# A change to a kernel

A Trainium2 kernel in raw Bass. Each change is traced through the code before it is run; then its result is given, and at the end why.

## The inputs

From the reference program:

~~~python
D_MODEL = 1024
BATCH = 1
SEQ = 128
DEPTH = 2
DEC_BATCH = 1
DEC_SEQ = 256
PAST_LEN = 128
GRID_W = 64
Q_BLOCK = 128
RET_CHUNK = 128
ROPE_BASE = 10000.0
EPS = 1e-6
MLA_HEADS = 8
MLA_NOPE = 64
MLA_ROPE = 32
MLA_V = 64
MLA_Q_LORA = 384
MLA_KV_LORA = 256
GQA_HEADS = 8
GQA_KV_HEADS = 2
GQA_HD = 64
RET_HEADS = 4
RET_DK = 64
RET_DV = 128
DIFF_HEADS = 4
DIFF_D = 64
DIFF_DV = 128
N_BRANCH = 4
BRANCH_W = 512
N_EXPERTS = 32
TOP_K = 4
N_GROUPS = 4
TOPK_GROUPS = 2
EXPERT_FF = 256
SHARED_FF = 256
ROUTE_SCALE = 2.5
IN_COLS = (MLA_Q_LORA + MLA_KV_LORA + MLA_ROPE
           + (GQA_HEADS + 2 * GQA_KV_HEADS) * GQA_HD
           + RET_HEADS * (2 * RET_DK + 2 * RET_DV)
           + DIFF_HEADS * (4 * DIFF_D + DIFF_DV)
           + N_BRANCH * D_MODEL)
kernel_name = "hybrid_diffusion_prefix_trunk_step"
~~~

The reference program's inputs, by name, type and shape:

~~~text
x_prompt: float32 [1, 128, 1024]
x_sample: float32 [1, 256, 1024]
cache_mla_ckv: float32 [1, 2, 128, 256]
cache_mla_kpe: float32 [1, 2, 128, 32]
cache_gqa_k: float32 [1, 2, 128, 2, 64]
cache_gqa_v: float32 [1, 2, 128, 2, 64]
cache_diff_k: float32 [1, 2, 128, 4, 2, 64]
cache_diff_v: float32 [1, 2, 128, 4, 128]
state_ret: float32 [1, 2, 2, 4, 64, 128]
c: float32 [1, 1024]
c_ctx: float32 [1024]
w_mod: float32 [2, 1024, 6144]
b_mod: float32 [2, 6144]
g_pre1: float32 [2, 1024]
g_post1: float32 [2, 1024]
g_pre2: float32 [2, 1024]
g_post2: float32 [2, 1024]
w_in: float32 [2, 1024, 8608]
g_mla_q: float32 [2, 384]
w_mla_uq: float32 [2, 384, 768]
g_mla_kv: float32 [2, 256]
w_mla_ukv: float32 [2, 256, 1024]
g_gqa_q: float32 [2, 64]
g_gqa_k: float32 [2, 64]
ret_decay: float32 [2, 2, 4]
g_ret: float32 [2, 512]
diff_lambda: float32 [2, 4, 64]
g_diff: float32 [2, 128]
w_br: float32 [2, 4, 512, 1024]
w_out: float32 [2, 1024, 1024]
w_router: float32 [2, 1024, 32]
b_router: float32 [2, 32]
w_exp_gu: float32 [2, 32, 1024, 512]
w_exp_down: float32 [2, 32, 256, 1024]
w_sh_gu: float32 [2, 1024, 512]
w_sh_down: float32 [2, 256, 1024]
~~~

## The kernel

This version passes the check below. Parts that the changes do not touch are left out, as marked.

~~~python
import math
from contextlib import ExitStack
import numpy as np
import concourse.bass as bass
from concourse import mybir
P = 128
D = 1024
KD = D // P
T = 3
DEPTH = 2
F32 = mybir.dt.float32
U32 = mybir.dt.uint32
ALU = mybir.AluOpType
ACT = mybir.ActivationFunctionType
AX = mybir.AxisListType.X
EPS = 1e-6
C = 512
Q_LORA, KV_LORA, M_ROPE, M_NOPE, M_V, M_HEADS = 384, 256, 32, 64, 64, 8
M_HD = M_NOPE + M_ROPE
HALF = M_HEADS // 2
HD, G_HEADS, G_KV = 64, 8, 2
R_HEADS, R_DK, R_DV = 4, 64, 128
F_HEADS, F_DV = 4, 128
# ... lines 24 to 28 left out
SEG = {}
_at = 0
for _name, _n in (("cq", Q_LORA), ("ckv", KV_LORA + M_ROPE), ("gq", G_HEADS * HD), ("gkv", 2 * G_KV * HD),
                  ("rqk", 2 * R_HEADS * R_DK), ("rv", R_HEADS * R_DV), ("rg", R_HEADS * R_DV),
                  ("dq", F_HEADS * 2 * HD), ("dk", F_HEADS * 2 * HD), ("dv", F_HEADS * F_DV)):
    SEG[_name] = (_at, _n)
    _at += _n
ZC = _at
SEGS = list(SEG)
Z_CQ, Z_CKV, Z_KPE = 0, Q_LORA, Q_LORA + KV_LORA
Z_GQ, Z_GK = SEG["gq"][0], SEG["gkv"][0]
Z_GV = Z_GK + G_KV * HD
Z_RQ = SEG["rqk"][0]
Z_RK = Z_RQ + R_HEADS * R_DK
Z_RV, Z_RG = SEG["rv"][0], SEG["rg"][0]
Z_DQ, Z_DK, Z_DV = SEG["dq"][0], SEG["dk"][0], SEG["dv"][0]
OUT_COLS = [Z_CQ, Z_GQ, Z_RQ, Z_DQ]
Z_MERGED = Z_RV
Z_M = Z_DQ
GAIN = {}
_at = 0
for _name, _n in (("q", Q_LORA), ("kv", KV_LORA), ("gq", HD), ("gk", HD), ("ret", R_HEADS * R_DV), ("diff", F_DV)):
    GAIN[_name] = slice(_at, _at + _n)
    _at += _n
GAINS = _at
K_ID, K_DF, K_DB, K_MF, K_MB, K_C64 = 0, 128, 256, 384, 512, 640
K_S64, K_C32, K_S32, K_POS, K_IOTA, K_N = 768, 896, 960, 1024, 1028, 1060
RANK_COLS = NE * NE
def constants():
# ... lines 58 to 65 left out
    for d, at_c, at_s in ((64, K_C64, K_S64), (32, K_C32, K_S32)):
# ... lines 67 to 70 left out
        for a, pos in enumerate((n // 64, n % 64)):
# ... lines 72 to 78 left out
    k[:, K_POS:K_POS + 4] = np.stack([p + 1, P - p, P - 1 - p, p], 1)
# ... lines 80 to 86 left out
class PsumJobs:
    def __init__(self):
        self.number, self.taker, self.rank, self.banks, self.before = {}, {}, {}, {}, {}
        self.taken = {"act": 0, "dve": 0}
        self.last = {}
    def add(self, key, taker, bank=None):
        assert key not in self.number
# ... lines 94 to 96 left out
        self.rank[key] = self.taken[taker]
        self.banks[key] = self.number[key] % 8 if bank is None else bank
        self.before[key] = self.last.get(self.banks[key])
# ... lines 100 to 102 left out
    def bank(self, key):
        return self.banks[key]
# ... lines 105 to 211 left out
STEP = (("xt0", "act"), ("xt1", "dve"), ("gu", "dve"), ("aT", "act"), ("y0", "act"), ("y1", "dve"))
TURN_JOBS, TURN_TAKEN = 2 * len(STEP), 6
JOBS = plan_jobs()
# ... lines 215 to 230 left out
def trunk(nc, a):
    J = JOBS
    with ExitStack() as ctx:
        def sb(name, n, parts=P):
            return ctx.enter_context(nc.sbuf_tensor(name, [parts, n], F32))
        const = sb("const", K_N)
        x = sb("x", T * D)
        hT = sb("hT", KD * T * P)
        zf = sb("zf", 13824)
        W = sb("W", SLOTS * SLOT)
        silT = sb("silT", KD * 2)
        gains = sb("gains", GAINS)
# ... lines 243 to 247 left out
        lamv = sb("lamv", 8)
        rdec = sb("rdec", 8)
        small = sb("small", 64)
        mu = sb("mu", 12)
        rrec = sb("rrec", 8)
        stat = sb("stat", 36)
        rs = sb("rs", 36)
        dec = sb("dec", 32)
# ... lines 256 to 259 left out
        kT = sb("kT", 2 * 4 * 4 * P)
# ... lines 261 to 269 left out
        c_dv = sb("c_dv", F_HEADS * F_DV)
        state0 = sb("state0", R_HEADS * R_DV)
        kdup = sb("kdup", 4 * G_KV * 2 * HD)
        rtmp = sb("rtmp", (G_HEADS + G_KV) * HD)
        psum = ctx.enter_context(nc.psum_tensor("psum", [P, 8, C], F32))
        names = ["psum_filled", "act_emptied", "dve_emptied", "params_in", "bmod_in",
                 "x_squared", "var_ready", "head_rs", "earlier_in", "root_ready", "xn_ready", "modT_ready",
                 "gp_ready", "dve_link", "act_link", "pool_link", "cq_ready", "ckv_ready",
                 "gqa_ready", "kdup_ready", "diff_roped", "qm_roped", "km_ready", "max_ready",
# ... lines 279 to 285 stand in the diff
        sems = [nc.alloc_semaphore(n) for n in names + landed_names]
        S = dict(zip(names + landed_names, sems))
        const_in = nc.alloc_semaphore("const_in")
        silc_in = nc.alloc_semaphore("silc_in")
# ... lines 290 to 293 left out
        def cview(at, n):
            return const[:, at:at + n]
# ... lines 296 to 308 left out
        kTv = kT[:, :].rearrange("p (s b n) -> p s b n", s=2, b=4)
        rsv = rs[:, :].rearrange("p (t n) -> p t n", t=T)
        statv = stat[:, :].rearrange("p (t n) -> p t n", t=T)
        kdv = kdup[:, :].rearrange("p (t k c d) -> p t k c d", t=4, k=G_KV, c=2)
        cqT = kT[:, 2048:2048 + 3 * T * P].rearrange("p (k n) -> p k n", k=3)
        ckvT = qT[:, 1536:1536 + 2 * 4 * P].rearrange("p (k n) -> p k n", k=2)
        qfb = vm[:, 0:T * R_HEADS * 2 * R_DK].rearrange("p (t h f d) -> p t h f d", t=T, h=R_HEADS, f=2)
        kfb = km[:, :].rearrange("p (t h f d) -> p t h f d", t=T, h=R_HEADS, f=2)
        qfbT = kTv[:, 0].rearrange("p b n -> p (b n)")[:, 0:4 * T * P].rearrange("p (h n) -> p h n", h=4)
        state1 = kTv[:, 0].rearrange("p b n -> p (b n)")[:, 1536:2048].rearrange("p (h v) -> p h v", h=R_HEADS)
        state2 = vm[:, 1536:2048].rearrange("p (h v) -> p h v", h=R_HEADS)
        state0v = state0[:, :].rearrange("p (h v) -> p h v", h=R_HEADS)
        state_ctx = c_dk
        mask = kdup[:, 0:512].rearrange("p (h n) -> p h n", h=R_HEADS)
        AT = [r.rearrange("p (h n) -> p h n", h=R_HEADS) for r in (PTb[:, 0:512], Pb[:, 0:512], Pb[:, 512:1024])]
        maskb = kdup[:, 512:1024].rearrange("p (h n) -> p h n", h=R_HEADS)
# ... lines 325 to 329 left out
        merged = z[:, :, Z_MERGED:Z_MERGED + D]
# ... lines 331 to 352 left out
        before = earlier.rearrange("p (i j) -> p i j", i=NE)
# ... lines 354 to 370 left out
        def bank(key, n=C, parts=slice(0, P)):
            return psum[parts, J.bank(key), 0:n]
# ... lines 373 to 380 left out
        def in_turn(turn, e, name):
            order = [(i, n) for i in range(2) for n, _ in STEP]
            at = order.index((e, name))
            taker = dict(STEP)[name]
            rank = sum(dict(STEP)[n] == taker for _, n in order[:at + 1])
# ... lines 386 to 389 left out
        def job_emptied(turn, e, name, less=0):
            _, sem, n = in_turn(turn, e, name)
# ... lines 392 to 400 left out
            def link(ins):
                n[0] += 1
                ins.then_inc(sem, 1)
                eng.wait_ge(sem, n[0])
# ... lines 405 to 437 left out
        def out_cols(g, h, t):
            if g in ("ma", "mb"):
                h = h + (HALF if g == "mb" else 0)
                return z[:, t, Z_CQ + M_V * h:Z_CQ + M_V * (h + 1)]
            if g == "g":
                return z[:, t, Z_GQ + HD * h:Z_GQ + HD * (h + 1)]
            return z[:, t, Z_DQ + F_DV * h:Z_DQ + F_DV * (h + 1)]
        with nc.Block() as block:
            @block.sync
            def _(sp):
                sp.dma_start(const[:, :], a["consts"]).then_inc(const_in, 16)
# ... lines 449 to 454 left out
            def _(act):
# ... lines 456 to 459 left out
                act.dma_start(a["y_slots"].rearrange("(p i) n -> p i n", i=NT)[:, NE:, :],
                              vm[:, None, 0:D].to_broadcast([P, NT - NE, D])).then_inc(zeros_out, 16)
            @block.vector
            def _(dve):
                nc.vector.memset(vm[:, 0:D], 0.0).then_inc(zeros_ready, 1)
        with nc.Fori(0, DEPTH) as l:
            with nc.Block() as block:
                @block.sync
                def _(sp):
                    def source(key):
# ... lines 470 to 472 left out
                        if kind == "z":
                            at, n = SEG[key[1]]
                            return rows(a["w_in"], l)[:, at:at + n], KD, n
                        if kind == "gl":
                            at = ZC + key[1] * D + key[2] * C
# ... lines 478 to 535 left out
                def _(pool):
# ... lines 537 to 543 left out
                    for n, at in enumerate((2 * D, 5 * D)):
                        pool.dma_start(a["gate_rows"][n], modrow[:, at:at + D]).then_inc(S["gates_out"], 16)
# ... lines 546 to 549 left out
                    pool.dma_start(row("diff_k"), z[:, 0, Z_DK:Z_DK + 512]).then_inc(S["cache_out"], 16)
# ... lines 551 to 554 left out
                    link(nc.gpsimd.tensor_tensor(qk, qk, rsv[:, :, 2:2 + heads, None].to_broadcast([P, T, heads, HD]), ALU.mult))
                    for g, h0, h1 in (("gq", 0, G_HEADS), ("gk", G_HEADS, heads)):
                        gain = gains[:, None, None, GAIN[g]].to_broadcast([P, T, h1 - h0, HD])
# ... lines 558 to 561 left out
                    for t in (1, 2):
                        link(rope(nc.gpsimd, link, t, qk[:, t], rtmp[:, :], heads, HD, K_C64, K_S64))
# ... lines 564 to 570 left out
                    for t in (1, 2):
                        for at in (Z_DQ, Z_DK):
                            ins = rope(nc.gpsimd, link, t, z[:, t, at:at + 512].rearrange("p (h d) -> p h d", d=HD), rtmp[:, :],
                                       2 * F_HEADS, HD, K_C64, K_S64)
                            if (t, at) != (2, Z_DK):
                                link(ins)
                    ins.then_inc(S["diff_roped"], 1)
                    pool.wait_ge(*emptied(("KV", 0)))
                    for r in range(2):
# ... lines 580 to 585 stand in the diff
                        pool.dma_start(gpost, spread(rows(a["g_post1" if n == 0 else "g_post2"], l))).then_inc(S["gates_in"], 16)
                    pool.wait_ge(*filled(("R", T - 1)))
                    nc.gpsimd.memset(ones, 1.0).then_inc(S["ones_ready"], 1)
                    pool.wait_ge(*filled(("mgT", 0)))
# ... lines 590 to 629 left out
                def _(act):
# ... lines 631 to 634 left out
                    for n, name in enumerate(("g_pre1", "g_pre2")):
                        dma(gpre[:, n * KD:(n + 1) * KD], rows(a[name], l).rearrange("(k p) -> p k", p=P), scattered=True)
                    for g, name in (("q", "g_mla_q"), ("kv", "g_mla_kv"), ("gq", "g_gqa_q"), ("gk", "g_gqa_k"),
                                    ("ret", "g_ret"), ("diff", "g_diff")):
                        dma(gains[:, GAIN[g]], spread(rows(a[name], l)))
                    dma(lamp[:, :], spread(rows(a["diff_lambda"], l).rearrange("a b -> (a b)")))
                    dma(lamv[:, 6:8], rows(a["lam_init"], l))
# ... lines 642 to 653 left out
                    def square_rows(v, junk_rows, sem):
                        for t in range(T):
                            nc.scalar.activation(junk_rows[:, t], v[:, t], ACT.Square,
                                                 accum_out=stat[:, t:t + 1]).then_inc(S[sem], 1)
                    def root(n, site):
                        act.wait_ge(S["var_ready"], site + 1)
                        nc.scalar.activation(rs[:, 0:n], stat[:, 0:n], ACT.Sqrt).then_inc(S["root_ready"], 1)
                    square_rows(xv, junk, "x_squared")
                    root(T, 0)
                    def modulated(name, n):
                        for k in range(KD):
                            act.wait_ge(*filled((name, k)))
                            for v, cols in ((0, slice(0, P)), (1, slice(P, T * P))):
                                ins = nc.scalar.activation(hTv[:, k, cols], psum[:, J.bank((name, k)), cols], ACT.Identity,
                                                           scale=modTv[:, 2 * n + 1, k, v:v + 1], bias=modTv[:, 2 * n, k, v:v + 1])
# ... lines 669 to 674 stand in the diff
                        for t in range(T):
# ... lines 676 to 697 stand in the diff
                            if i < len(m):
                                key = m[i]
                                n = P * len(keys_of(key[2]))
# ... lines 701 to 703 left out
                                if i >= 4:
                                    act.wait_ge(*emptied(("O",) + m[i - 4]))
                                nc.scalar.activation(Pb[:, (i % 3) * 384:(i % 3) * 384 + n], bank(("S",) + key, n), ACT.Exp,
                                                     bias=nmax[:, i % 4:i % 4 + 1], scale=1.0,
                                                     accum_out=rsum[:, i % 4:i % 4 + 1]).then_inc(S["act_emptied"], 1)
                            if 2 <= i < len(m) + 2 and J.taker[("PT",) + m[i - 2]] == "act":
                                empty_turned(i - 2, m)
                    def empty_turned(i, m):
# ... lines 712 to 714 left out
                        if i >= 2:
                            act.wait_ge(*filled(("O",) + m[i - 2]))
                        nc.scalar.activation(PTb[:, (i % 2) * 384:(i % 2) * 384 + n], bank(key, n),
                                             ACT.Copy).then_inc(S["act_emptied"], 1)
                    for c, g in enumerate(("ma", "mb")):
                        for t in range(T):
# ... lines 721 to 723 left out
                            nc.scalar.activation(qmv[:, t], bank(("qm", c, t), 384).rearrange("p (h d) -> p h d", h=HALF),
                                                 ACT.Copy).then_inc(S["act_emptied"], 1)
                        for h in range(HALF):
# ... lines 727 to 729 left out
                            nc.scalar.activation(qTv[0:M_HD, c, h, :], bank(("mqT", c, h), 384, slice(0, M_HD)), ACT.Copy,
                                                 scale=M_HD ** -0.5).then_inc(S["act_emptied"], 1)
                        softmax_maps(g)
                    for b in range(4):
                        act.wait_ge(*filled(("gqT", b)))
                        nc.scalar.activation(qTv[:, 0, b, :], bank(("gqT", b), 384), ACT.Copy,
                                             scale=HD ** -0.5).then_inc(S["act_emptied"], 1)
                    softmax_maps("g")
                    act.wait_ge(*filled(("gkT", 1)))
                    for h in range(R_HEADS):
                        nc.scalar.activation(mask[:, h], cview(K_DF, P), ACT.Exp, scale=small[:, 32 + h:33 + h])
                        ins = nc.scalar.activation(maskb[:, h], cview(K_DB, P), ACT.Exp, scale=small[:, 36 + h:37 + h])
                    ins.then_inc(S["masks_raw"], 1)
                    for b in range(4):
                        act.wait_ge(*filled(("dqT", b)))
                        nc.scalar.activation(qTv[:, 1, b, :], bank(("dqT", b), 384), ACT.Copy,
                                             scale=HD ** -0.5).then_inc(S["act_emptied"], 1)
                    m = MAPS["d"]
                    for i in range(len(m) + 2):
                        if i < len(m):
                            n = P * len(keys_of(m[i][2]))
                            for w in range(2):
# ... lines 752 to 758 left out
                                nc.scalar.activation(Pb[:, s * 384:s * 384 + n], bank((("S1", "S2")[w],) + m[i], n), ACT.Exp,
                                                     bias=nmax[:, r:r + 1], scale=1.0,
                                                     accum_out=rsum[:, r:r + 1]).then_inc(S["act_emptied"], 1)
                        if 1 <= i < len(m) + 1:
                            empty_turned(i - 1, m)
# ... lines 764 to 770 stand in the diff
                    for b in range(2):
                        act.wait_ge(*filled(("rkT", b)))
                        nc.scalar.activation(qTv[:, 0, 2 + b, :], bank(("rkT", b), 384), ACT.Copy).then_inc(S["act_emptied"], 1)
                    for h in range(R_HEADS):
                        act.wait_ge(*filled(("qfbT", h)))
# ... lines 776 to 782 stand in the diff
                        for c in range(2):
                            for t in range(T):
                                i = (n * 2 + c) * T + t
# ... lines 786 to 793 stand in the diff
                        nc.scalar.activation(hTv[:, k, :], bank(("mgT", k), 384), ACT.Copy).then_inc(S["act_emptied"], 1)
                    for c in range(2):
                        for t in range(T):
                            act.wait_ge(*filled(("out", c, t)))
                            nc.scalar.activation(m_row[:, t, c * C:(c + 1) * C], bank(("out", c, t)), ACT.Copy).then_inc(S["act_emptied"], 1)
                    act.wait_ge(*emptied(("out", 1, T - 1)))
                    square_rows(m_row, merged, "x_squared")
                    root(T, 3)
                    act.wait_ge(S["x_ready"], 1)
                    square_rows(xv, cmpj, "x_squared")
                    root(T, 4)
                    modulated("h2", 1)
                    for t in range(T):
                        act.wait_ge(*filled(("hrow", t, 1)))
                        nc.scalar.activation(xn2[:, t, C:], bank(("hrow", t, 1)), ACT.Copy).then_inc(S["act_emptied"], 1)
                    act.wait_ge(*filled(("route",)))
                    nc.scalar.activation(rt[:, R_EXP], bank(("route",), T * NE).rearrange("p (t e) -> p t e", t=T), ACT.Exp,
                                         scale=-1.0).then_inc(S["act_emptied"], 1)
# ... lines 812 to 816 left out
                    for t in range(T + 1):
# ... lines 818 to 820 left out
                        if t:
                            act.wait_ge(*filled(("aT", "s", t - 1)))
                            nc.scalar.activation(aT[:, (t - 1) % 2].rearrange("p f n -> p (f n)"), bank(("aT", "s", t - 1), FF),
                                                 ACT.Copy).then_inc(S["act_emptied"], 1)
                    for i in range(2):
                        act.wait_ge(*filled(("xt", i, 0)))
                        nc.scalar.activation(xT[:, i, 0:4].rearrange("p k n -> p (k n)"), psum[:, BANK_XT, :], ACT.Copy).then_inc(S["act_emptied"], 1)
                    act.wait_ge(*filled(("gu", 0)))
                    nc.scalar.activation(silu[:, 0, :], psum[:, BANK_GU, 0:FF], ACT.Silu).then_inc(S["silu_ready"], 1)
                    turns = turns_of(act)
                    def steps(turn, last=False):
                        for e in range(2):
                            less = LESS["filled"][e] if last else 0
                            if not last:
                                act.wait_ge(*job_filled(turn, e, "xt0"))
                                nc.scalar.activation(xT[:, e, 0:4].rearrange("p k n -> p (k n)"), psum[:, BANK_XT, :],
                                                     ACT.Copy).then_inc(S["act_emptied"], 1)
                            if not (last and e == 1):
                                act.wait_ge(*job_filled(turn, e, "gu", 2 if last else 0))
                                nc.scalar.activation(silu[:, 1 - e, :], psum[:, BANK_GU + 1 - e, 0:FF], ACT.Silu).then_inc(S["silu_ready"], 1)
                            act.wait_ge(*job_filled(turn, e, "aT", less))
                            nc.scalar.activation(aT[:, e].rearrange("p f n -> p (f n)"), psum[:, BANK_AT, 0:FF],
                                                 ACT.Copy).then_inc(S["act_emptied"], 1)
                            act.wait_ge(*job_filled(turn, e, "y0", less))
                            act.wait_ge(S[f"y_written{e}"], turn * 16 + 16)
                            nc.scalar.activation(yrow[:, e, 0:C], psum[:, BANK_Y, :], ACT.Copy).then_inc(S["act_emptied"], 1)
# ... lines 847 to 853 left out
                def _(dve):
                    V = nc.vector
                    link = linker(dve, S["dve_link"])
                    def variance(at, n, count, site):
                        V.tensor_scalar(stat[:, at:at + n], stat[:, at:at + n], 1.0 / count, EPS, ALU.mult,
                                        ALU.add).then_inc(S["var_ready"], 1)
                        one_over_root(n, site)
                    def one_over_root(n, site):
                        dve.wait_ge(S["root_ready"], site + 1)
# ... lines 863 to 865 left out
                        V.tensor_copy(dst, src).then_inc(S["dve_emptied"], 1)
# ... lines 867 to 883 left out
                    V.scalar_tensor_tensor(small[:, 0:8], rdec[:, :], -1.0, rdec[:, :], ALU.mult, ALU.max).then_inc(S["absx_ready"], 1)
                    dve.wait_ge(S["expx_ready"], 1)
                    V.tensor_scalar(small[:, 16:24], small[:, 8:16], 1.0, None, ALU.add).then_inc(S["u_ready"], 1)
                    dve.wait_ge(S["u_ready"], 1)
# ... lines 888 to 890 left out
                    dve.wait_ge(S["ln_ready"], 1)
                    link(V.tensor_tensor(small[:, 40:48], small[:, 40:48], small[:, 24:32], ALU.add))
                    V.scalar_tensor_tensor(small[:, 32:40], rdec[:, :], 0.0, small[:, 40:48], ALU.min, ALU.subtract).then_inc(S["lg_ready"], 1)
                    lp = lamp[:, :].rearrange("p (q c d) -> p q c d", q=2, c=2)
                    link(V.tensor_tensor(lp[:, :, 0], lp[:, :, 0], lp[:, :, 1], ALU.mult))
                    V.tensor_reduce(lamv[:, 0:2], lp[:, :, 0], AX, ALU.add).then_inc(S["lam_dots"], 1)
                    dve.wait_ge(S["lam_exps"], 1)
# ... lines 898 to 900 left out
                    link(V.tensor_scalar(gains[:, GAIN["diff"]], gains[:, GAIN["diff"]], lamv[:, 7:8], None, ALU.mult))
                    dve.wait_ge(S["dec_ready"], 1)
# ... lines 903 to 918 left out
                    ins.then_inc(S["var_ready"], 1)
                    dve.wait_ge(S["root_ready"], 2)
                    V.reciprocal(rs[:, 0:36], rs[:, 0:36]).then_inc(S["head_rs"], 1)
# ... lines 922 to 946 left out
                    def softmax_maps(g):
                        m = MAPS[g]
                        for i in range(len(m) + 3):
                            if i < len(m):
                                largest(("S",) + m[i])
                            if 2 <= i < len(m) + 2 and J.taker[("PT",) + m[i - 2]] == "dve":
                                n = P * len(keys_of(m[i - 2][2]))
                                if i >= 4:
                                    dve.wait_ge(*filled(("O",) + m[i - 4]))
                                s = (i - 2) % 2
                                empty(("PT",) + m[i - 2], PTb[:, s * 384:s * 384 + n], bank(("PT",) + m[i - 2], n))
                            if i >= 3:
# ... lines 959 to 961 left out
                                dve.wait_ge(*filled(("O",) + key))
                                V.tensor_scalar(out_cols(*key), bank(("O",) + key, HD), rrec[:, s:s + 1], None,
                                                ALU.mult).then_inc(S["dve_emptied"], 1)
# ... lines 965 to 971 left out
                            V.tensor_copy(vmv[:, kt, c * HALF:(c + 1) * HALF, :], both[:, :, M_NOPE:]).then_inc(S["dve_emptied"], 1)
# ... lines 973 to 987 left out
                    for dst, at, q in ((qfb, Z_RQ, 0), (kfb, Z_RK, 2)):
                        src = z[:, :, at:at + R_HEADS * R_DK].rearrange("p t (h d) -> p t h d", h=R_HEADS)
                        for f in range(2):
                            decay = dec[:, None, 4 * (q + f):4 * (q + f) + 4, None].to_broadcast([P, T, R_HEADS, R_DK])
                            ins = V.tensor_tensor(dst[:, :, :, f, :], src, decay, ALU.mult)
                    ins.then_inc(S["qkfb_ready"], 1)
                    chunk = dec[:, 16:20, None].to_broadcast([P, R_HEADS, R_DV])
                    dve.wait_ge(S["masks_raw"], 1)
                    link(V.tensor_tensor(mask, mask, const[:, None, K_MF:K_MF + P].to_broadcast([P, R_HEADS, P]), ALU.mult))
                    link(V.tensor_tensor(maskb, maskb, const[:, None, K_MB:K_MB + P].to_broadcast([P, R_HEADS, P]), ALU.mult))
# ... lines 998 to 1002 left out
                    def difference(i):
# ... lines 1004 to 1007 left out
                        link(V.reciprocal(rrec[:, r:r + 2], rsum[:, r:r + 2]))
                        link(V.tensor_scalar(rrec[:, r + 1:r + 2], rrec[:, r + 1:r + 2], lamv[:, 5:6], None, ALU.mult))
                        link(V.tensor_scalar(p2, p2, rrec[:, r + 1:r + 2], None, ALU.mult))
                        V.scalar_tensor_tensor(p1, p1, rrec[:, r:r + 1], p2, ALU.mult, ALU.add).then_inc(S["pd_ready"], 1)
# ... lines 1012 to 1021 left out
                    V.tensor_tensor(state2[0:64], state1[0:64], psum[0:64, J.bank(("KV", 1)), :].rearrange("p (h v) -> p h v", h=R_HEADS),
                                    ALU.add).then_inc(S["dve_emptied"], 1)
                    dve.wait_ge(*filled(("KV", 2)))
                    V.tensor_tensor(state1[64:128], state1[64:128], psum[64:128, J.bank(("KV", 2)), :].rearrange("p (h v) -> p h v", h=R_HEADS),
                                    ALU.add).then_inc(S["dve_emptied"], 1)
                    dve.wait_ge(*emptied(("KV", 2)))
                    V.tensor_copy(state1[0:64], state0v[0:64]).then_inc(S["state_ready"], 1)
                    for t in range(T):
                        for odd in range(2):
                            key = ("A", t, odd)
# ... lines 1032 to 1058 stand in the diff
                        for c in range(2):
                            for t in range(T):
                                i = GATES.index((n, c, t))
                                dst = merged[:, t, c * C:(c + 1) * C]
                                dve.wait_ge(*emptied(("gl", n, c, t)))
                                dve.wait_ge(*filled(("br", n, c, t)))
                                V.tensor_tensor(dst if n == 0 else gtmp, bank(("br", n, c, t)), gs[i % 2],
                                                ALU.mult).then_inc(S["dve_emptied"], 1)
# ... lines 1067 to 1073 stand in the diff
                        dve.wait_ge(S["gates_in"], 48 * (n + 1))
                        for v in range(2):
                            ins = V.tensor_tensor(gp[:, v], gp[:, v], gpost, ALU.mult)
                        link(ins)
                        dve.wait_ge(S["x_squared"], T * (2 if n == 0 else 4))
                        variance(0, T, D, site)
                        for t in range(T):
                            ins = V.scalar_tensor_tensor(rows_m[:, t], rows_m[:, t], rs[:, t:t + 1], gp[:, min(t, 1)], ALU.mult, ALU.mult)
# ... lines 1082 to 1086 left out
                    variance(0, T, D, 4)
                    for t in range(T):
                        ins = V.tensor_scalar(xn2[:, t], xv[:, t], rs[:, t:t + 1], None, ALU.mult)
# ... lines 1090 to 1094 left out
                    link(V.reciprocal(rt[:, R_SC], rt[:, R_SC]))
                    link(V.tensor_tensor(rt[:, R_SEL], rt[:, R_SC], brt[:, None, :].to_broadcast([P, T, NE]), ALU.add))
# ... lines 1097 to 1104 left out
                    def rank(v, dst, n):
                        c1, c2 = cmp1[:, :, 0:n, 0:n], cmp2[:, :, 0:n, 0:n]
                        vj, vi = v[:, :, None, :].to_broadcast([P, T, n, n]), v[:, :, :, None].to_broadcast([P, T, n, n])
                        link(V.tensor_tensor(c2, vj, vi, ALU.is_equal))
                        link(V.tensor_tensor(c2, c2, before[:, None, 0:n, 0:n].to_broadcast([P, T, n, n]), ALU.mult))
                        link(V.tensor_tensor(c1, vj, vi, ALU.is_gt))
                        link(V.tensor_tensor(c1, c1, c2, ALU.add))
                        link(V.tensor_reduce(dst, c1, AX, ALU.add))
# ... lines 1113 to 1124 left out
                    V.tensor_scalar(chosen, rt[:, R_RANK], float(TOPK), None, ALU.is_lt).then_inc(S["chosen_ready"], 1)
# ... lines 1126 to 1131 left out
                    def product(gu, s, n):
                        dve.wait_ge(S["silu_ready"], n)
                        V.tensor_tensor(av[:, s], psum[:, gu, FF:2 * FF], silu[:, s], ALU.mult).then_inc(S["dve_emptied"], 1)
# ... lines 1135 to 1147 left out
                    V.scalar_tensor_tensor(row_more, counts[:, T], float(P), row_base, ALU.is_gt, ALU.add).then_inc(S["dve_emptied"], 1)
# ... lines 1149 to 1194 left out
                    def steps(turn, last=False):
                        for e in range(2):
                            less = LESS["filled"][e] if last else 0
                            if not last:
                                dve.wait_ge(*job_filled(turn, e, "xt1"))
                                V.tensor_copy(xT[:, e, 4:8].rearrange("p k n -> p (k n)"), psum[:, BANK_XT + 1, :]).then_inc(S["dve_emptied"], 1)
# ... lines 1201 to 1204 left out
                            V.tensor_copy(yrow[:, e, C:], psum[:, BANK_Y + 1, :]).then_inc(S["dve_emptied"], 1)
# ... lines 1206 to 1215 left out
                def _(pe):
                    def bank_free(key):
                        if J.before[key] is not None:
                            pe.wait_ge(*emptied(J.before[key]))
# ... lines 1220 to 1231 left out
                                                     for k in range(k_tiles)]).then_inc(S["psum_filled"], 1)
# ... lines 1233 to 1277 left out
                    def weigh_values(mp, s):
# ... lines 1279 to 1282 left out
                        multiply(key, bank(key, F_DV if g == "d" else HD),
                                 [(PTb[:, s * 384 + b * P:s * 384 + (b + 1) * P], values(g, h, kt))
                                  for b, kt in enumerate(keys_of(t))]).then_inc(S["psum_filled"], 1)
# ... lines 1286 to 1323 left out
                    for i in range(len(m) + 2):
                        if i < len(m):
                            _, h, t = m[i]
# ... lines 1327 to 1340 left out
                    for b in range(2):
                        turn_rows(("rqT", b), [z[:, t, Z_RQ + b * P:Z_RQ + (b + 1) * P] for t in range(T)])
# ... lines 1343 to 1345 left out
                    for h in range(R_HEADS):
                        turn_rows(("qfbT", h), [qfb[:, t, h].rearrange("p f d -> p (f d)") for t in range(T)])
                    def retained(t, h):
                        return z[:, t, Z_RV + h * R_DV:Z_RV + (h + 1) * R_DV]
                    def part(key, h):
                        return psum[:, J.bank(key), h * P:(h + 1) * P]
                    for t in range(T):
                        bank_free(("KV", t))
                        for h in range(R_HEADS):
# ... lines 1355 to 1365 left out
                    pe.wait_ge(*emptied(("qfbT", R_HEADS - 1)))
                    pe.wait_ge(S["state_ready"], 1)
                    for t in range(T):
                        bank_free(("R", t))
                        pe.wait_ge(*emptied(("A", t, 1)))
                        for h in range(R_HEADS):
                            pairs = [(AT[t][:, h, :], retained(t, h))]
                            if t:
                                pairs.append((qfbT[:, h, t * P:(t + 1) * P], (state1, state2)[t - 1][:, h, :]))
# ... lines 1375 to 1381 stand in the diff
                            pe.wait_ge(*landed(("gl", n, c)))
                            pe.wait_ge(*landed(("br", n, c)))
                            for t in range(T):
# ... lines 1385 to 1388 left out
                    pe.wait_ge(S["merged_ready"], 1)
                    for k in range(KD):
                        turn_rows(("mgT", k), [merged[:, t, k * P:(k + 1) * P] for t in range(T)])
# ... lines 1392 to 1405 left out
                    for t in range(T):
                        ins = multiply(("route",), psum[:, J.bank(("route",)), t * NE:(t + 1) * NE],
                                       [(hTv[:, k, t * P:(t + 1) * P], wr[:, k * NE:(k + 1) * NE]) for k in range(KD)])
                    ins.then_inc(S["psum_filled"], 1)
                    def turn_product(dst, s):
                        for f in range(2):
                            ins = nc.tensor.transpose(psum[:, dst, f * P:(f + 1) * P], av[:, s, f * P:(f + 1) * P], ident)
                        ins.then_inc(S["psum_filled"], 1)
                    def down(dst, s, w, c):
                        multiply(None, psum[:, dst, :], [(aT[:, s, f, :], expert_dn(w)[:, f, c * C:(c + 1) * C]) for f in range(2)]
# ... lines 1416 to 1462 left out
                    pe.wait_ge(S["act_emptied"], J.taken["act"])
                    pe.wait_ge(S["dve_emptied"], J.taken["dve"])
# ... lines 1465 to 1496 left out
        with nc.Block() as block:
            @block.sync
            def _(sp):
# ... lines 1500 to 1517 left out
    arrays.update(consts=consts, earlier=earlier, lam_init=lam_init, no_tokens=no_tokens)
# ... lines 1519 to 1527 left out
~~~

## The check

Each version is built for the chip and then run in the instruction-level simulator with its race detector on. The run must end, and the outputs must be finite and agree with the reference within bounds. A version can fail by a data race, a semaphore race, a deadlock, NaN or inf, wrong values, a read of memory that it has not written, or a refusal by the build. The simulator fills memory that was never written with NaN and refuses most reads of bytes that still belong to an earlier tile.

## Change 1, to the kernel above

~~~diff
--- before.py
+++ after.py
@@ -279,7 +279,7 @@
                  "pd_ready", "lam_ready", "absx_ready", "expx_ready", "u_ready", "ln_ready", "lg_ready",
                  "dec_ready", "qkfb_ready", "masks_raw", "mask_ready", "state_ready", "state_out", "ro_ready",
                  "do_ready", "gate_ready", "merged_ready", "m_squared", "x_ready", "chosen_ready", "slots_ready", "ones_ready", "gathers", "sp_steps", "table_reset", "slots_out", "table_in", "rows_out", "tables_ready", "summed", "silu_ready",
-                 "lam_dots", "lam_exps", "head_normed"]
+                 "lam_dots", "lam_exps", "head_normed", "mean_ready", "ret_squared", "branch_rs"]
         names += ["gates_out", "gates_in", "cache_out"] + [f"{n}{i}" for n in ("x_landed", "y_written", "index_copied") for i in range(2)]
         names += [f"y_landed{i}" for i in range(6)]
         landed_names = [f"w_landed{i}" for i in range(SLOTS)] + ["gu_landed0", "gu_landed1", "dn_landed0", "dn_landed1"]
@@ -580,6 +580,19 @@
                         so = out["state_ret"][0][bass.ds(l, 1)].rearrange("o r h k v -> (o r) k h v")[r]
                         pool.dma_start(so, state_ctx[64 * r:64 * r + 64, :].rearrange("p (h v) -> p h v", h=R_HEADS)
                                        ).then_inc(S["cache_out"], 16)
+                    def head_rows(at):
+                        return z[:, :, at:at + 512].rearrange("p t (h d) -> p t h d", d=128)
+                    def of_heads(v):
+                        return v.rearrange("p (t h) -> p t h", t=T)[:, :, :, None].to_broadcast([P, T, 4, 128])
+                    ro, do, rr = head_rows(Z_RQ), head_rows(Z_DQ), z[:, :, Z_RQ:Z_RQ + 512]
+                    pool.wait_ge(S["branch_rs"], 1)
+                    link(nc.gpsimd.tensor_tensor(ro, ro, of_heads(mu[:, :]), ALU.add))
+                    link(nc.gpsimd.tensor_tensor(ro, ro, of_heads(rs[:, 0:12]), ALU.mult))
+                    link(nc.gpsimd.tensor_tensor(rr, rr, gains[:, None, GAIN["ret"]].to_broadcast([P, T, 512]), ALU.mult))
+                    nc.gpsimd.tensor_tensor(rr, rr, z[:, :, Z_RG:Z_RG + 512], ALU.mult).then_inc(S["head_normed"], 1)
+                    link(nc.gpsimd.tensor_tensor(do, do, of_heads(rs[:, 12:24]), ALU.mult))
+                    nc.gpsimd.tensor_tensor(do, do, gains[:, None, None, GAIN["diff"]].to_broadcast([P, T, 4, 128]), ALU.mult
+                                            ).then_inc(S["head_normed"], 1)
                     def fetch_gates(n):
                         for v in range(2):
                             pool.dma_start(gp[:, v, :], spread(a["gate_rows"][n, v])).then_inc(S["gates_in"], 16)
@@ -669,6 +682,22 @@
                             ins.then_inc(S["act_emptied"], 1)
                     act.wait_ge(S["modT_ready"], 1)
                     modulated("h1", 0)
+                    def decays():
+                        act.wait_ge(S["absx_ready"], 1)
+                        nc.scalar.activation(small[:, 8:16], small[:, 0:8], ACT.Exp, scale=-1.0).then_inc(S["expx_ready"], 1)
+                        act.wait_ge(S["u_ready"], 1)
+                        nc.scalar.activation(small[:, 24:32], small[:, 16:24], ACT.Ln).then_inc(S["ln_ready"], 1)
+                        act.wait_ge(S["lg_ready"], 1)
+                        for q in range(4):
+                            f = q % 2
+                            nc.scalar.activation(dec[:, 4 * q:4 * q + 4], small[:, 32 + 4 * f:36 + 4 * f], ACT.Exp,
+                                                 scale=const[:, K_POS + q:K_POS + q + 1])
+                        for f in range(2):
+                            ins = nc.scalar.activation(dec[64 * f:64 * f + 64, 16:20], small[64 * f:64 * f + 64, 32 + 4 * f:36 + 4 * f],
+                                                       ACT.Exp, scale=float(P))
+                        ins.then_inc(S["dec_ready"], 1)
+                        act.wait_ge(S["lam_dots"], 1)
+                        nc.scalar.activation(lamv[:, 2:4], lamv[:, 0:2], ACT.Exp).then_inc(S["lam_exps"], 1)
                     act.wait_ge(S["gates_out"], 32)
                     for s in SEGS:
                         at, n = SEG[s]
@@ -676,22 +705,10 @@
                             act.wait_ge(*filled(("z", s, t)))
                             nc.scalar.activation(z[:, t, at:at + n], bank(("z", s, t), n),
                                                  ACT.Silu if s == "rg" else ACT.Copy).then_inc(S["act_emptied"], 1)
-                    act.wait_ge(S["absx_ready"], 1)
-                    nc.scalar.activation(small[:, 8:16], small[:, 0:8], ACT.Exp, scale=-1.0).then_inc(S["expx_ready"], 1)
-                    act.wait_ge(S["u_ready"], 1)
-                    nc.scalar.activation(small[:, 24:32], small[:, 16:24], ACT.Ln).then_inc(S["ln_ready"], 1)
-                    act.wait_ge(S["lg_ready"], 1)
-                    for q in range(4):
-                        f = q % 2
-                        nc.scalar.activation(dec[:, 4 * q:4 * q + 4], small[:, 32 + 4 * f:36 + 4 * f], ACT.Exp,
-                                             scale=const[:, K_POS + q:K_POS + q + 1])
-                    for f in range(2):
-                        ins = nc.scalar.activation(dec[64 * f:64 * f + 64, 16:20], small[64 * f:64 * f + 64, 32 + 4 * f:36 + 4 * f],
-                                                   ACT.Exp, scale=float(P))
-                    ins.then_inc(S["dec_ready"], 1)
-                    act.wait_ge(S["lam_dots"], 1)
-                    nc.scalar.activation(lamv[:, 2:4], lamv[:, 0:2], ACT.Exp).then_inc(S["lam_exps"], 1)
-                    root(36, 1)
+                        if s == "gq":
+                            decays()
+                        if s == "rv":
+                            root(36, 1)
                     def softmax_maps(g):
                         m = MAPS[g]
                         for i in range(len(m) + 3):
@@ -764,7 +781,12 @@
                         if i >= 2:
                             key = m[i - 2]
                             act.wait_ge(*filled(("O",) + key))
-                            nc.scalar.activation(out_cols(*key), bank(("O",) + key, F_DV), ACT.Copy).then_inc(S["act_emptied"], 1)
+                            _, h, t = key
+                            nc.scalar.activation(out_cols(*key), bank(("O",) + key, F_DV), ACT.Copy)
+                            if i >= 7:
+                                act.wait_ge(S["act_emptied"], J.rank[("O",) + m[i - 7]])
+                            nc.scalar.activation(rtmp[:, (i % 5) * F_DV:(i % 5 + 1) * F_DV], bank(("O",) + key, F_DV), ACT.Square,
+                                                 accum_out=stat[:, 12 + t * 4 + h:13 + t * 4 + h]).then_inc(S["act_emptied"], 1)
                     for b in range(2):
                         act.wait_ge(*filled(("rqT", b)))
                         nc.scalar.activation(qTv[:, 0, b, :], bank(("rqT", b), 384), ACT.Copy).then_inc(S["act_emptied"], 1)
@@ -776,7 +798,17 @@
                         nc.scalar.activation(qfbT[:, h, :], bank(("qfbT", h), 384), ACT.Copy).then_inc(S["act_emptied"], 1)
                     for t in range(T):
                         act.wait_ge(*filled(("R", t)))
-                        nc.scalar.activation(z[:, t, Z_RQ:Z_RQ + 512], bank(("R", t)), ACT.Copy).then_inc(S["act_emptied"], 1)
+                        for h in range(R_HEADS):
+                            ins = nc.scalar.activation(z[:, t, Z_RQ + h * R_DV:Z_RQ + (h + 1) * R_DV],
+                                                       psum[:, J.bank(("R", t)), h * R_DV:(h + 1) * R_DV], ACT.Copy,
+                                                       accum_out=mu[:, t * 4 + h:t * 4 + h + 1])
+                        ins.then_inc(S["act_emptied"], 1)
+                    act.wait_ge(S["mean_ready"], 1)
+                    for i in range(T * R_HEADS):
+                        t, h = divmod(i, R_HEADS)
+                        ins = nc.scalar.activation(kT[:, 2048 + i * R_DV:2048 + (i + 1) * R_DV], z[:, t, Z_RQ + h * R_DV:Z_RQ + (h + 1) * R_DV],
+                                                   ACT.Square, bias=mu[:, i:i + 1], scale=1.0, accum_out=stat[:, i:i + 1])
+                    ins.then_inc(S["ret_squared"], 1)
                     dma(earlier, a["earlier"], "earlier_in")
                     root(24, 2)
                     for n in range(NBR):
@@ -786,8 +818,6 @@
                                 act.wait_ge(*filled(("gl", n, c, t)))
                                 if i >= 2:
                                     act.wait_ge(S["dve_emptied"], J.rank[("br", *GATES[i - 2])])
-                                if i < 2:
-                                    act.wait_ge(S["head_normed"], 1)
                                 nc.scalar.activation(gs[i % 2], bank(("gl", n, c, t)), ACT.Sigmoid).then_inc(S["act_emptied"], 1)
                     for k in range(1, KD, 2):
                         act.wait_ge(*filled(("mgT", k)))
@@ -1032,27 +1062,12 @@
                             dve.wait_ge(*filled(key))
                             V.tensor_tensor(AT[t][:, odd::2], bank(key, 2 * P).rearrange("p (h n) -> p h n", h=2), mask[:, odd::2],
                                             ALU.mult).then_inc(S["dve_emptied"], 1)
-                    def heads_of(at):
-                        return z[:, :, at:at + 512].rearrange("p t (h d) -> p t h d", d=128)
-                    def per_head(v):
-                        return v.rearrange("p (t h) -> p t h", t=T)
-                    ro, do = heads_of(Z_RQ), heads_of(Z_DQ)
                     dve.wait_ge(*emptied(("R", T - 1)))
-                    link(V.tensor_reduce(per_head(mu[:, :]), ro, AX, ALU.add))
-                    link(V.tensor_scalar(mu[:, :], mu[:, :], 1.0 / R_DV, None, ALU.mult))
-                    link(V.tensor_tensor(ro, ro, per_head(mu[:, :])[:, :, :, None].to_broadcast([P, T, 4, 128]), ALU.subtract))
-                    for n, v in enumerate((ro, do)):
-                        s4 = kT[:, n * 1536:(n + 1) * 1536].rearrange("p (t h d) -> p t h d", t=T, h=4)
-                        link(V.tensor_tensor(s4, v, v, ALU.mult))
-                        link(V.tensor_reduce(per_head(stat[:, 12 * n:12 * n + 12]), s4, AX, ALU.add))
-                    variance(0, 24, 128, 2)
-                    for n, v in enumerate((ro, do)):
-                        link(V.tensor_tensor(v, v, per_head(rs[:, 12 * n:12 * n + 12])[:, :, :, None].to_broadcast([P, T, 4, 128]), ALU.mult))
-                    rr = z[:, :, Z_RQ:Z_RQ + 512]
-                    link(V.tensor_tensor(rr, rr, gains[:, None, GAIN["ret"]].to_broadcast([P, T, 512]), ALU.mult))
-                    link(V.tensor_tensor(rr, rr, z[:, :, Z_RG:Z_RG + 512], ALU.mult))
-                    V.tensor_tensor(do, do, gains[:, None, None, GAIN["diff"]].to_broadcast([P, T, 4, 128]), ALU.mult).then_inc(S["head_normed"], 1)
-                    dve.wait_ge(S["head_normed"], 1)
+                    V.tensor_scalar(mu[:, :], mu[:, :], -1.0 / R_DV, None, ALU.mult).then_inc(S["mean_ready"], 1)
+                    dve.wait_ge(S["ret_squared"], 1)
+                    V.tensor_scalar(stat[:, 0:24], stat[:, 0:24], 1.0 / R_DV, EPS, ALU.mult, ALU.add).then_inc(S["var_ready"], 1)
+                    dve.wait_ge(S["root_ready"], 3)
+                    V.reciprocal(rs[:, 0:24], rs[:, 0:24]).then_inc(S["branch_rs"], 1)
                     for n in range(NBR):
                         for k in range(4):
                             empty(("oT", n, k), oT[:, k, :], bank(("oT", n, k), 384))
@@ -1067,7 +1082,7 @@
                                 dve.wait_ge(*emptied(("br", n, c, t)))
                                 if n:
                                     link(V.tensor_tensor(dst, dst, gtmp, ALU.add))
-                    V.tensor_copy(mu[:, 0:1], merged[:, 0, 0:1]).then_inc(S["merged_ready"], 1)
+                    V.tensor_copy(rrec[:, 0:1], merged[:, 0, 0:1]).then_inc(S["merged_ready"], 1)
                     for k in range(0, KD, 2):
                         empty(("mgT", k), hTv[:, k, :], bank(("mgT", k), 384))
                     def residual(rows_m, n, site):
@@ -1375,7 +1390,8 @@
                             ins = multiply(("R", t), part(("R", t), h), pairs)
                         ins.then_inc(S["psum_filled"], 1)
                     for n in range(NBR):
-                        pe.wait_ge(S["head_normed"], 1)
+                        if n >= 2:
+                            pe.wait_ge(S["head_normed"], n - 1)
                         for k in range(4):
                             turn_rows(("oT", n, k), [z[:, t, OUT_COLS[n] + k * P:OUT_COLS[n] + (k + 1) * P] for t in range(T)])
                         for c in range(2):
~~~

### Trace

1. The hunks, in order.
- Names: three semaphores added, `mean_ready`, `ret_squared`, `branch_rs`.
- Pool: six new `tensor_tensor` on `z` columns Z_RQ..+512 and Z_DQ..+512, reading `mu`, `rs[:, 0:24]`, `gains`, `z[Z_RG]`; waits `branch_rs`; two increments of `head_normed`.
- ACT: `decays()` moves to after segment "gq", `root(36, 1)` to after "rv".
- ACT diff loop: the Copy of ("O",…) loses its increment; a Square into `rtmp` slot `i % 5` with `accum_out` into `stat[:, 12:24]` takes it.
- ACT ("R", t): four Copies with `accum_out` into `mu`; then 12 Squares into `kT[:, 2048:]`, sums into `stat[:, 0:12]`, `ret_squared`.
- ACT: the `head_normed` wait before the first two Sigmoids into `gs` is removed.
- DVE: normalisation block replaced by three small ops; its own `head_normed` wait goes; the dummy copy goes to `rrec`.
- PE: `head_normed` waited only for n >= 2, value n - 1.

2. Can the moved `decays()` and `root(36, 1)` deadlock? SEGS runs cq, ckv, gq, gkv, rqk, rv, rg, dq, dk, dv. `decays()` waits on `absx_ready`, `u_ready`, `lg_ready`, `lam_dots`, all raised by DVE ops on `rdec`, `small`, `lamp`, none of which needs a `z` segment in the printed lines. `root(36, 1)` waits `var_ready >= 2`. Of its statistics, `rsv[:, :, 2:2 + heads]` is the ten heads; with cq and ckv that is 12 per tile, 36 in all. Those come from cq, ckv, gq, gkv, all emptied before "rv". The DVE waits in lines 903 to 918 are left out. If they name only those segments there is no cycle.

3. Does an earlier `head_rs` release a reader of later segments too soon? Pool stores `z[:, 0, Z_DK:...]` and ropes Z_DQ and Z_DK. In the old order `root(36, 1)` came after every segment, so `head_rs` covered dq, dk and dv as a side effect. It now comes before rg, dq, dk, dv are copied. The waits ahead of the rope of Z_DQ (lines 546 to 549, 564 to 570) are left out. The `diff_k` store stands ahead of the `rsv` multiply on Pool, so it never depended on `head_rs`; it needed some other wait, and that wait also precedes the rope in Pool's stream. Read that way, the rope of Z_DQ and Z_DK stays behind the dk copy.

4. Diff loop slots. MAPS["d"] holds 4 heads × 3 tiles = 12 maps, so i runs 0..13 and the O step runs for i = 2..13. `rtmp` is 10 × 64 = 640 columns = 5 × 128, so slot 4 ends at 640, in bounds. The slots for i = 2..6 are 2, 3, 4, 0, 1. At i = 7 slot 2 returns; its earlier writer was i = 2, key m[0] = m[7 - 7]. The wait `act_emptied >= J.rank[("O",) + m[i - 7]]` is met by exactly that Square's increment. At i = 13 slot 3 was written at i = 8, key m[6] = m[13 - 7]. The counts agree.

5. Who used `rtmp` before? Pool's `rope`, last at the instruction carrying `diff_roped`. The diff maps need the roped Z_DQ turned by PE, and ACT waits `filled(("O",) + key)` after that, so the Square follows the last rope through PE.

6. The Copy without an increment. Both it and the Square read the same bank from the same engine. The Trainium skill, "PSUM — Partial Sum Buffer", states that the ScalarE queue is strict FIFO and that a semaphore attached to an engine instruction fires on its completion. One increment per job is kept, so every rank is unchanged. The Copy's output at Z_DQ is read by Pool only after `branch_rs`, far down the ACT chain.

7. `stat` and `rs`. ACT writes `stat[:, 12 + t*4 + h]`, columns 12..23, the (t h) order of `of_heads(rs[:, 12:24])`. Earlier users were DVE's site-1 write and ACT's Sqrt in `root(36, 1)`, with many `filled` waits between them. DVE scales `stat[:, 0:24]` after `ret_squared`, which follows all ACT writes. The divisor 1/128 fits both R_DV and F_DV. `var_ready` reaches 3 there, `root(24, 2)` waits for 3, and DVE waits `root_ready >= 3`, matching `site + 1`. The Sqrt overwrites `rs[:, 0:24]`, ordered as before. Pool reads `rs` until its fifth op. The next write of `rs` is `root(T, 3)`, which comes after ("oT", 3), and that waits `head_normed >= 2`.

8. `mu`. ACT accumulates columns t*4+h, 0..11; the last Copy for t = 2 raises the count that DVE awaits in `emptied(("R", T - 1))`. DVE turns it into −mean and raises `mean_ready`; ACT waits on it. That wait also orders ACT's re-read of `z[Z_RQ]` after its own writes. Square gives (x − mean)², and Pool's `ALU.add` of −mean equals the old subtract. `accum_out` already appears with Square and Exp; the Trainium skill does not say whether the builder restricts it for Copy. The old dummy write to `mu[:, 0:1]` moved to `rrec`, whose last use is `difference`, long before and behind linked ops.

9. The junk at `kT[:, 2048:3584]`. `kT` has 4096 columns, so it is in bounds. It lies in the s = 1 half, clear of `qfbT` (0..1536) and `state1` (1536..2048). The last PE reads of that half were the diff scores, finished before `filled(("R", t))`. The 12 destinations are disjoint.

10. `head_normed` and PE. OUT_COLS[2] = Z_RQ waits for 1, raised by the `Z_RG` multiply; OUT_COLS[3] = Z_DQ waits for 2. Both come from Pool in order, and values 1 and 2 each have one source. The op on `do` after the unlinked increment touches other columns. For n = 0, 1 PE reads Z_CQ and Z_GQ, finished in the softmax phases. No cycle: `branch_rs` needs only steps placed before the branch loops.

11. The overlap that the removed waits used to close. Column numbers: Z_RQ = 1440, Z_RV = 1952, Z_RG = 2464, Z_DQ = 2976. `merged = z[:, :, Z_MERGED:Z_MERGED + D]` with `Z_MERGED = Z_RV` covers 1952..2976, so c = 1 covers 2464..2976, exactly Z_RG. For n = 0 DVE writes `dst = merged[:, t, c * C:(c + 1) * C]` directly. Its waits are `emptied(("gl", 0, 1, t))` and `filled(("br", 0, 1, t))`. Pool reads those bytes in `tensor_tensor(rr, rr, z[:, :, Z_RG:Z_RG + 512], ALU.mult)`. Is the DVE write ordered after that read? Before, DVE did the read itself and then ran `dve.wait_ge(S["head_normed"], 1)`. That line is gone. PE skips `head_normed` for n = 0, ACT's wait before the Sigmoids is gone, and bank reuse involves only ACT and DVE. `branch_rs` precedes both accesses and orders neither against the other. No printed line links them, so this is a read on Pool against a write on DVE with no order.

12. Remaining places. The junk of step 9 against `oT` or `gs`: their views are left out. Pool's operands are all SBUF, so they are legal. Pool's later `filled(("R", T - 1))` wait is already met.

13. Weighing. Steps 4 to 10 close on quoted waits; steps 2, 3 and 12 rest partly on omitted lines. Step 11 has no closing line on any schedule. It would also corrupt the retention gate if DVE wins, but the unordered pair is met in layer 0, before outputs are compared. The forecast is a data race on `z[:, :, 2464:2976]`.

Verdict before the run: it fails with a data race (chance of passing: 7 in 100).

### Result

The version failed with a data race.

~~~text
RaceCondition: Single-core race (core 0)
WRITE(zf) without proper synchronization with prior op READ(zf) which is Pool instruction #54, but this WRITE is only synchronized with Pool instructions through #48.
Prior Instruction I-788 :  PL TensorTensor wait:S[pool_link]>=23 out=[dt.float32@zf_set+1440:[[13824, 128], [4512, 3], [1, 512]]] in=[dt.float32@zf_set+1440:[[13824, 128], [4512, 3], [1, 512]], dt.float32@zf_set+2464:[[13824, 128], [4512, 3], [1, 512]]] op=AluOpType.mult  update:S[head_normed]++1
Current Instruction I-2737 : DVE TensorTensor wait:S[psum_filled]>=324 out=[dt.float32@zf_set+2464:[[13824, 128], [1, 512]]] in=[dt.float32@psum_set+1536:[[4096, 128], [1, 512]], dt.float32@kT_set+512:[[4096, 128], [1, 512]]] op=AluOpType.mult  update:S[dve_emptied]++1
~~~

## Trying a fix

Step 11 found this fault. Pool #54 (I-788) reads `zf` from 2464, the Z_RG multiply; DVE I-2737 writes 512 columns there as n = 0, c = 1, while synchronized only through Pool #48. DVE needs `head_normed >= 1` before that first c = 1 product.

~~~diff
--- before.py
+++ after.py
@@ -1076,4 +1076,6 @@
                                 i = GATES.index((n, c, t))
                                 dst = merged[:, t, c * C:(c + 1) * C]
+                                if (n, c, t) == (0, 1, 0):
+                                    dve.wait_ge(S["head_normed"], 1)
                                 dve.wait_ge(*emptied(("gl", n, c, t)))
                                 dve.wait_ge(*filled(("br", n, c, t)))
~~~

The first increment of `head_normed` sits on the reading multiply itself, so all three tiles are covered and later DVE writes follow in order. No cycle: Pool needs only `branch_rs`, raised before this loop. The second increment comes later on Pool, as it already does for the PE wait of 1. A hidden fault in the omitted views of `oT`, `gtmp` or `ones` is the main remaining risk, judged modest. Chance of passing: 82 in 100.

The patched version passed the check.

The run confirms that the one wait closes the race and that no other fault showed; the patched version was not run on a chip. The patch cures the fault. It gives up the overlap of the products from n = 0, c = 1 on with Pool's work up to the gate multiply; the n = 0, c = 0 products stay free. "Pool needs only `branch_rs`" is false: Pool's stream also stands behind `pool.wait_ge(*emptied(("KV", 0)))`, met earlier too. The forecast's risk about `oT`, `gtmp` and `ones` guessed at left-out lines.

## Why change 1 failed

In the passing kernel DVE did the gate read itself under `link`, then ran `dve.wait_ge(S["head_normed"], 1)` before any write to `merged`.

The deciding rule is in the Trainium skill, "Trainium Architecture — The Big Picture": engines run in parallel and are ordered only by semaphores. The aliasing comes from the code. A chip is exposed too: if DVE writes first, Pool multiplies by merged values instead of the gate (not run).

The trace in hindsight. One clause of step 13 is false: steps 4 to 10 do not all close on quoted waits, since steps 4, 5, 8 and 9 also rest on left-out lines, as listed below. Step 11 decided it, and its columns 1440, 1952, 2464 and 2976 recount correctly.

Steps 2, 3 and 12 rested on left-out lines, as did the last users of `rtmp`, the upper half of `kT` and `rrec` in steps 5, 9 and 8, and the 12 maps of step 4. The patched version keeps all those lines, and its pass settles them for the simulator only. The build accepted `accum_out` on Copy (step 8). The message shows one `gs` buffer at `kT` offset 512, clear of the junk at 2048..3584 (step 12).

To carry over. When a block of work moves to another engine, turn every aliased view of the shared buffer into column numbers. Check that each later write on a different engine is ordered, through some semaphore chain, after the moved block's reads and writes of those columns, and each later read there after its writes.
